# A change to a kernel

A Trainium2 kernel in raw Bass. Each change is traced through the code before it is run; then its result is given, and at the end why.

## The inputs

From the reference program:

~~~python
D_MODEL = 1024
BATCH = 1
SEQ = 256
DEPTH = 1
GRID_W = 64
CTX_LEN = 256
D_MIX = D_MODEL
D_FOURIER = D_MIX // 4
FOURIER_GROUPS = 4
D_FG = D_FOURIER // FOURIER_GROUPS
HEAD_DIM = 64
NA_HEADS = (D_MIX // 2) // HEAD_DIM
D_NA = NA_HEADS * HEAD_DIM
D_CONV = D_MIX - D_FOURIER - D_NA
CONV_WIDTH = 3
D_IN_PROJ = D_FOURIER + 3 * D_NA + 3 * D_CONV
NA_KH = 8
NA_KW = 16
NA_QB = 16
NA_KB = 32
N_GROUPS = 4
EXPERTS_PER_GROUP = 8
N_EXPERTS = N_GROUPS * EXPERTS_PER_GROUP
TOP_K = 2
D_EXPERT = 512
EPS = 1e-6
NEG_INF = -1e30
DEPTH_2 = 4
N_HEADS = D_MODEL // HEAD_DIM
SWA_KV_HEADS = max(1, N_HEADS // 8)
N_MIXERS = 3
SB_BLOCK = 128
MOBA_BLOCK = 256
MOBA_TOPK = 3
MOBA_QCHUNK = 16
SWA_WINDOW = 128
ROPE_THETA = 10000.0
D_FF = -(-8 * D_MODEL // (3 * 256)) * 256
_drawn_inputs = setup_inputs
def setup_inputs(seed=0):
    out = dict(first_inputs(seed))
    for name, value in second_inputs(seed + 1).items():
        if name != "x":
            out[name + "_2"] = value
    return out
def setup_inputs(seed=0):
    import zlib
    import numpy as np
    out = dict(_drawn_inputs(seed))
    spreads = {}
    factors = {'norm2': 2.68,
     'rpb': 8.0,
     'b_rg': 8.0,
     'b_re': 5.396,
     'norm_gain_2': 4.065,
     'moba_qk_gain_2': 8.0,
     'swa_qk_gain_2': 8.0,
     'swa_sinks_2': 200.0}
    for name, (base, spread) in spreads.items():
        noise = np.random.default_rng([zlib.crc32(name.encode()), seed]).standard_normal(out[name].shape)
        drawn = base * np.exp(spread * noise) if base else spread * noise
        out[name] = __import__('jax').numpy.asarray(drawn.astype(out[name].dtype))
    for name, factor in factors.items():
        out[name] = (out[name] * factor).astype(out[name].dtype)
    return out
~~~

## The kernel

This version passes the check below. Parts that the changes do not touch are left out, as marked.

~~~python
from contextlib import ExitStack
import numpy as np
import concourse.bass as bass
from concourse import mybir
F32 = mybir.dt.float32
F32R = mybir.dt.float32r
ALU = mybir.AluOpType
ACT = mybir.ActivationFunctionType
AX = mybir.AxisListType
P = 128
D = 1024
KT = D // P
T = 256
# ... lines 14 to 27 left out
FT = DFF // P
GU = FT // 2
MODS = 6 * KT
RING = 3
SLOT = 4096
# ... lines 33 to 57 left out
PHASES = (
    [("ada_head", N_HEAD - 1, SLOT), ("mix", 2, SLOT), ("na", 3 * NA_PAIRS, SLOT), ("out_0", 2, SLOT), ("moe", 3 * E // 2, SLOT)]
    + [ph for i in range(LAYERS) for ph in
       (*((("kv", 1, 3 * KT * P), ("qs", 2, SLOT)) if KINDS[i] == "swa" else ((f"v_{i}", 2, SLOT), (f"qk_{i}", PAIRS // 2, SLOT))),
        (f"out_{i + 1}", 2, SLOT), (f"gu_{i}", GU, SLOT), (f"down_{i}", KT, FT * P))]
)
FIRST = {}
_at = 0
for _name, _n, _ in PHASES:
    FIRST[_name] = _at
    _at += _n
def build(nc, ins, out):
    layers = range(LAYERS)
    ctx = ExitStack()
    with ctx:
        offset = {}
        def sb(name, shape):
            offset[name] = -(-nc.sbuf_base // 32) * 32
            return ctx.enter_context(nc.sbuf_tensor(name, shape, F32))
        def as_parts(name, shape):
            return nc.alloc_sbuf_tensor_at(name + "_parts", shape, F32R, offset=offset[name])
        def sem(name):
            return ctx.enter_context(nc.semaphore(name))
# ... lines 81 to 86 left out
        xsq = sb("xsq", [P, KT, T])
        xn = sb("xn", [P, KT, T])
        hT = sb("hT", [P, KT, T])
        rinv = sb("rinv", [P, T])
        mixT = sb("mixT", [P, KT, T])
        work = sb("work", [P, 3, 4 * 2 * T])
        gact = [sb(f"gact{s}", [P, 2, T]) for s in range(RING)]
# ... lines 94 to 113 left out
        bank = [ctx.enter_context(nc.psum_tensor(f"bank{i}", [P, 512], F32)) for i in range(8)]
# ... lines 115 to 136 left out
        def split_views(ring, xsq, xn, hT, mixT, work, qk, qn, qr, vv):
            v = {"xsq": xsq, "hT": hT}
            v["whi"] = [(xn if f < 2 else mixT)[:, 4 * (f % 2):4 * (f % 2) + 4, :].rearrange("p a (b n) -> p (a b) n", n=P) for f in range(4)]
            v["whd"] = [b[:, 0:P * (hi - lo)] for b, lo, hi in zip(
                (flat(mixT)[:, 0:4 * T], flat(mixT)[:, 4 * T:], flat(vv), flat(work)[:, FT * T:]), parts, parts[1:])]
            v["hid_hi"] = [b[:, :].rearrange("p (t n) -> p t n", t=2) for b in (qk, qn, qr)] + [
                b[:, 2 * c:2 * c + 2, :] for b in (xn, hT) for c in range(4)]
            v["hid"] = flat(work)[:, 0:FT * T].rearrange("p (f t) -> p f t", f=FT)
            v["w_gu"] = lambda n, f: ring[n % RING][:, :].rearrange("p (k n) -> p k n", k=KT)[:, :, f * P:(f + 1) * P]
            v["w_piece"] = lambda n, f: ring[n % RING][:, f * KT * P:(f + 1) * KT * P]
            v["w_down"] = lambda n, f: ring[n % RING][:, parts[f] * P:parts[f + 1] * P]
            return v
        full = split_views(ring, xsq, xn, hT, mixT, work, qk, qn, qr, vv)
        part = split_views([as_parts(f"ring{s}", [P, SLOT]) for s in range(RING)],
# ... lines 151 to 156 stand in the diff
                    nc.alloc_sbuf_tensor_at("w_out_hi1", [P, KT, P], F32R, offset=offset["gact0"])]
        w_out_hi = [t[:, :, :] for t in w_out_hi] + part["whi"][0:2]
        piece_hi = [w_out_hi[1], w_out_hi[0], nc.alloc_sbuf_tensor_at("piece_hi2", [P, KT, P], F32R, offset=offset["qn"])[:, :, :]]
        piece_hi = [b.rearrange("p k n -> p (k n)") for b in piece_hi]
        vv_all = flat(xn).rearrange("p (t d) -> p t d", t=TT)
        htok = flat(xn).rearrange("p (t d) -> p t d", t=TT)
        pos = logit[:, :, 0:E]
        xg = flat(xsq)[:, 0:KT * PACK * CAP].rearrange("p (k n) -> p k n", k=KT)
        pick = flat(mixT)[:, 0:TT * PACK * CAP].rearrange("p (t n) -> p t n", t=TT)
        spread = flat(mixT)[:, T:2 * T].rearrange("p (t n) -> p t n", t=TT)
# ... lines 167 to 177 left out
        landed = [sem(f"landed{s}") for s in range(RING)]
        used = [sem(f"used{s}") for s in range(RING)]
        loaded, const_loaded, rest_loaded, ctx_loaded, x_loaded, bias_loaded, side_loaded, head_loaded, head_used = (
            sem(n) for n in ("loaded", "const_loaded", "rest_loaded", "ctx_loaded", "x_loaded", "bias_loaded", "side_loaded", "head_loaded", "head_used"))
        sq_added = sem("sq_added")
        ms_ready, ms_two = (sem(n) for n in ("ms_ready", "ms_two"))
        side_landed = [sem(f"side_landed{c}") for c in range(3)]
        spare_landed, spare_used, comb_made = sem("spare_landed"), sem("spare_used"), sem("comb_made")
        ada_landed = [sem(f"ada_landed{s}") for s in range(3)]
        ada_used, ada_taken, mods_taken = sem("ada_used"), sem("ada_taken"), sem("mods_taken")
        halves_landed, halves_sum = sem("halves_landed"), sem("halves_sum")
        rows_ready, ada_cols, ada_sum = sem("rows_ready"), sem("ada_cols"), sem("ada_sum")
        silu_done, mods_step, mods_ready = (sem(n) for n in ("silu_done", "mods_step", "mods_ready"))
        sq_ready, ssq_done, ln_ms, rinv_ready, xn_ready, h_ready = (
            sem(n) for n in ("sq_ready", "ssq_done", "ln_ms", "rinv_ready", "xn_ready", "h_ready"))
        y_done, x_done = sem("y_done"), sem("x_done")
        pool_made = sem("pool_made")
        mix_proj, mix_dve, dft_pe, dft_act = (sem(n) for n in ("mix_proj", "mix_dve", "dft_pe", "dft_act"))
        na = {n: sem("na_" + n) for n in (
            "qk_proj", "qk_ready", "v_ready", "scores", "s_ready", "mx", "m_ready", "e_ready", "rs", "p_ready",
            "t_done", "pt_act", "pt_dve", "o_done", "o_ready", "ada_row", "ada_done", "ada_ready")}
        sk = {n: sem("sb_" + n) for n in (
            "qk_proj", "qk_ready", "v_ready", "scores", "zm_ready", "abs", "exp", "ln", "sp_ready", "suffix",
            "w_ready", "a_ready", "o_done", "o_ready")}
        sf = {n: sem("sf_" + n) for n in (
            "qk_proj", "squared", "ssum", "ln", "rinv", "qn_ready", "rope", "rot", "qr_ready", "v_ready", "scores",
            "s_ready", "mx", "m_ready", "sink_in", "e_ready", "rs", "p_ready", "t_done", "pt_act", "pt_dve",
            "o_done", "o_ready")}
        sw = {n: sem("sw_" + n) for n in ("k_proj", "squared", "sin_ready", "k_ready")}
        route_done, route_act, route_step, hot_ready, top_ready, sel_ready, ranked, win_ready = (
            sem(n) for n in ("route_done", "route_act", "route_step", "hot_ready", "top_ready", "sel_ready", "ranked", "win_ready"))
        tok_turned, tok_act, y_sum = (sem(n) for n in ("tok_turned", "tok_act", "y_sum"))
        comb_turned, comb_ready, comb_sel, comb_bc, moe_gu, moe_silu, moe_mul, moe_hid = (
            sem(n) for n in ("comb_turned", "comb_ready", "comb_sel", "comb_bc", "moe_gu", "moe_silu", "moe_mul", "moe_hid"))
        picked, gathered, x_packed, spread_ready, spread_turned, spread_taken, e_silu, e_hidden, e_turned, e_taken, y_taken, y_spread = (
            sem(n) for n in ("picked", "gathered", "x_packed", "spread_ready", "spread_turned", "spread_taken", "e_silu", "e_hidden",
                             "e_turned", "e_taken", "y_taken", "y_spread"))
# ... lines 215 to 221 stand in the diff
            return ring[n % RING]
        def split_count(i, step, down=False):
            return (GU + KT) * i + (GU if down else 0) + step
        def wait_chunk(eng, n, r=0):
            eng.wait_ge(landed[n % RING], 16 * (n // RING + 1) + 16 * r)
        def wait_used(eng, n, r=0):
            eng.wait_ge(used[n % RING], n // RING + 1 + r)
        def steps(eng, lo, hi, body):
            rounds = (hi - lo) // RING
            if rounds >= 2:
# ... lines 232 to 240 left out
        def moe_branches(eng, expert, packed, before=None, last=None, rest=None):
# ... lines 242 to 257 left out
        def wait_expert(eng, c, h, p):
            if h:
                eng.wait_ge(ada_used, SIDE + c + 1 + 3 * p)
            else:
                wait_used(eng, FIRST["moe"] + c, p)
# ... lines 263 to 267 left out
        k_raw = gact[1][:, :, :].rearrange("p a n -> p (a n)")
        kr = gact[0]
# ... lines 270 to 274 left out
        four_heads = (qk[:, :], gact[2][:, :, :].rearrange("p a n -> p (a n)"))
# ... lines 276 to 285 left out
        def group_of(i, part):
            return (0, 0, 1, 3)[part] if i == 0 else 4 * i + part
# ... lines 288 to 321 left out
        def piece_chunk(layer, p):
            return FIRST[f"v_{layer}"] + p // 4 if p < V_PIECES else FIRST[f"qk_{layer}"] + (p - V_PIECES) // 4
# ... lines 324 to 332 left out
        def _(sp):
# ... lines 334 to 340 left out
            for name, count, width in PHASES:
                n0 = FIRST[name]
                def load(step, r):
                    if n0 + step >= RING:
                        wait_used(sp, n0 + step - RING, r)
                    sp.dma_start(slot(n0 + step)[:, 0:width], ins[name][step + RING * r]).then_inc(landed[(n0 + step) % RING], 16)
                if name == "ada_head":
                    for step in range(count):
                        load(step, 0)
                        for dst, src, landed_in in between[step]:
                            sp.dma_start(dst, src).then_inc(landed_in, 16)
# ... lines 352 to 365 left out
                if name == "mix":
                    for dst, src, landed_in in behind:
                        sp.dma_start(dst, src).then_inc(landed_in, 16)
# ... lines 369 to 372 left out
        def _(pool):
            pool.wait_ge(bias_loaded, 16)
            pool.wait_ge(rest_loaded, 16)
            for c in range(TT * NA_HEADS):
                m = nc.gpsimd.tensor_tensor(b16[:, c, :], b16[:, c, :], cst("mask_na"), ALU.add)
# ... lines 378 to 385 left out
            wait_used(pool, FIRST["out_0"] - RING)
# ... lines 387 to 409 left out
        def _(pe):
            mm = nc.tensor.matmul
            def norm(e):
                b = norm_bank(e)
                for k in range(KT):
                    pe.wait_ge(sq_ready, tiles_before(e) + k + 1)
                    m = mm(b[:, 0:T], cst("ones"), xsq[:, k, :], start=k == 0, stop=k == KT - 1)
                m.then_inc(ssq_done, 1)
            def norm_of_sums(e):
                b = norm_bank(e)
                pe.wait_ge(sq_added, (KT - 2) * (e - 4))
                mm(b[:, 0:T], cst("ones"), xsq[:, 0, :], start=True, stop=False)
                pe.wait_ge(sq_ready, tiles_before(e) + KT)
                mm(b[:, 0:T], cst("ones"), xsq[:, KT - 1, :], start=False, stop=True).then_inc(ssq_done, 1)
            def norm_twice():
                pe.wait_ge(pool_made, 2)
                for k in range(KT):
                    pe.wait_ge(sq_ready, KT * 3 + k + 1)
                    a = mm(bank[3][:, 0:T], cst("ones"), xsq[:, k, :], start=k == 0, stop=k == KT - 1)
                    b = mm(bank[2][:, 0:T], norm_sq[:, k, :], xsq[:, k, :], start=k == 0, stop=k == KT - 1)
                a.then_inc(ssq_done, 1)
                b.then_inc(ssq_done, 1)
            def project(dst, w, lo, h, ready=None):
                for k in range(KT):
                    if ready is not None:
                        pe.wait_ge(h_ready, ready + k + 1)
                    m = mm(dst, w[:, k, lo:lo + P], h[:, k, :], start=k == 0, stop=k == KT - 1)
                return m
            def rows(dst, w, lo, n, h, t0=0, t1=TT, ready=None):
                for t in range(t0, t1):
                    for k in range(KT):
                        if ready is not None and t == t0:
                            pe.wait_ge(h_ready, ready + k + 1)
                        m = mm(dst[:, t, :], h[:, k, t * P:(t + 1) * P], w[:, k, lo:lo + n], start=k == 0, stop=k == KT - 1)
                return m
            def split_product(dst, w, x, start, stop, shared=False):
# ... lines 446 to 451 stand in the diff
                g = group_of(i, 3)
                for c in range(2):
                    n = FIRST[f"out_{i + 1}"] + c
                    for f in range(4):
                        if (c, f) == (1, 0):
                            pe.wait_ge(ada_taken, g + 1)
                        pe.wait_ge(attn_lo, out_splits(i) + 4 * c + f + 1)
                        for k in range(KT):
                            if (c, f, k) == (0, 0, KT - 1):
                                if last_output:
                                    last_output()
                                pe.wait_ge(o_low, PAIRS * (i + 1))
                            m = split_product(bank[(4 + 4 * c + f) % 8][:, 0:T], (w_out_hi[f][:, k, :], part["w_gu"](n, f)[:, k, :]),
# ... lines 465 to 468 left out
            def mix_out(d, k0, k1):
                n = FIRST["out_0"] + d // 4
# ... lines 471 to 487 left out
            def four_tiles(dst, c, w):
                for k in range(4):
                    for q in range(4):
                        kk = 4 * (q // 2) + k
                        m = mm(dst[32 * q:32 * q + 32, :], c[:, kk, :], w[:, kk, q % 2 * T:(q % 2 + 1) * T], start=k == 0, stop=k == 3)
                return m
            def ada(n, dst, r=0):
                wait_chunk(pe, n, r)
                four_tiles(dst, c_wide, chunk3(n, 512)).then_inc(used[n % RING], 1)
            def ada_columns(dst, row, c):
                out4 = dst.rearrange("p (h f c) -> p f h c", h=2, f=2)
# ... lines 499 to 501 left out
            def sum_rows(m, dst):
                pe.wait_ge(ada_sum, sums_before(m) + KT)
                for q in range(4):
                    r = mm(dst[32 * q:32 * q + 32, :], cst("ones", 0, 32), ada_buffer(m)[:, q * T:(q + 1) * T], start=True, stop=True)
# ... lines 506 to 527 left out
            n = FIRST["mix"]
            wait_chunk(pe, n)
            rows(bank[0][:, :].rearrange("p (t n) -> p t n", t=TT), chunk3(n, 512), 0, T, hT, ready=0).then_inc(mix_proj, 1)
            project(bank[1][:, 0:T], chunk3(n, 512), 256, hT)
            project(bank[1][:, T:2 * T], chunk3(n, 512), 384, hT).then_inc(used[n % RING], 1)
# ... lines 533 to 537 left out
            project(bank[2][:, 0:T], chunk3(n, 512), 0, hT)
            project(bank[2][:, T:2 * T], chunk3(n, 512), 128, hT).then_inc(mix_proj, 1)
            pe.wait_ge(rinv_ready, 2)
            project(bank[3][:, 0:T], chunk3(n, 512), 256, hT)
            project(bank[3][:, T:2 * T], chunk3(n, 512), 384, hT).then_inc(used[n % RING], 1)
# ... lines 543 to 563 left out
            n0 = FIRST["na"]
            def na_pair(j, first, last):
                s = slot(n0)
                r = j
                if not last:
                    wait_chunk(pe, n0, r)
# ... lines 570 to 579 left out
                    rows(v4[:, 2:4, :], w, 2 * P, P, hcT).then_inc(used[n0 % RING], 1)
# ... lines 581 to 620 left out
            for d in range(6):
                m = mix_out(d, KT - 1, KT)
                if d % 2:
                    m.then_inc(used[FIRST["out_0"] % RING] if d == 3 else y_done, 1)
            for d in range(6, KT):
                mix_out(d, 0, KT).then_inc(used[(FIRST["out_0"] + 1) % RING] if d == 7 else y_done, 1)
# ... lines 627 to 648 left out
            n0 = FIRST["moe"]
            def expert_chunk(c, h, p):
# ... lines 651 to 653 left out
                wait_chunk(pe, n0 + c, p)
# ... lines 655 to 712 left out
            def expert(e, h, p):
                pe.wait_ge(comb_sel, e + 1)
                mm(bank[3][:, 0:T], cst("ones")[0:E, :], comb_e[:, 0:T], start=True, stop=True).then_inc(comb_bc, 1)
                w_gu = [expert_chunk(c, h, p).rearrange("p (k n) -> p k n", k=4) for c in range(2)]
# ... lines 717 to 744 left out
            def rest():
                norm_twice()
                for i in layers:
# ... lines 748 to 910 left out
                    def swa_keys():
                        n = FIRST["kv"]
                        wait_chunk(pe, n)
                        w = chunk3(n, 3 * P)
                        project(bank[0][:, 0:T], w, 0, hT, x0)
                        project(bank[0][:, T:2 * T], w, P, hT).then_inc(sw["k_proj"], 1)
                        rows(bank[1][:, 0:T].rearrange("p (t n) -> p t n", t=TT), w, 2 * P, P, hT).then_inc(used[n % RING], 1)
                        pe.wait_ge(sw["squared"], 1)
                        mm(bank[2][:, :], cst("headones"), xsq[:, 0:2, :], start=True, stop=True).then_inc(sf["ssum"], 1)
                    def swa_query(j, k0, k1):
                        n = FIRST["qs"] + j // 4
# ... lines 922 to 924 left out
                        for k in range(k0, k1):
                            m = mm(bank[j % 2][:, 0:T], w[:, k, j % 4 * P:(j % 4 + 1) * P], hT[:, k, :], start=k == 0, stop=k == KT - 1)
                        if k1 == KT:
                            m.then_inc(used[n % RING] if j % 4 == 3 else sf["qk_proj"], 1)
                    def swa_square_sum(j):
                        pe.wait_ge(sw["squared"], j + 2)
                        mm(bank[2][:, 0:T], cst("headones"), xsq[:, 0, :], start=True, stop=True).then_inc(sf["ssum"], 1)
# ... lines 932 to 991 left out
                    else:
                        moba()
                    pe.wait_ge(o_low, PAIRS * (i + 1) - 1)
                    out_proj(i, {"sb": lambda: sb_output(PAIRS - 1), "swa": lambda: swa_values(PAIRS - 1), "moba": lambda: moba_output(PAIRS - 1)}[KINDS[i]])
                    if i + 1 in layers:
                        pe.wait_ge(x_done, KT * (2 + 2 * i) + 4)
                        group_rows(group_of(i + 1, 0), "ffn", 0, 1)
                    norm_of_sums(5 + 2 * i)
                    if i + 1 in layers:
                        group_rows(group_of(i + 1, 0), "ffn", 1)
# ... lines 1002 to 1016 stand in the diff
                            pe.wait_ge(w_lo, 4 * split_count(i, 0) + f + 1)
# ... lines 1018 to 1025 stand in the diff
                    for step in range(RING):
# ... lines 1027 to 1033 stand in the diff
                    def down(step, r):
                        n = n1 + step
                        if step >= RING - 1:
                            pe.wait_ge(x_done, KT * (3 + 2 * i) + step - (RING - 1) + RING * r)
                        b = bank[5 + step % RING]
                        for f in range(4):
                            pe.wait_ge(w_lo, 4 * split_count(i, step, True) + f + 1 + 4 * RING * r)
                            for k in range(parts[f], parts[f + 1]):
                                if step == 0:
                                    pe.wait_ge(f_lo, GU * i + k // 2 + 1)
                                at = (k - parts[f]) * P
                                m = split_product(b[:, 0:T], (part["whd"][f][:, at:at + P], part["w_down"](n, f)[:, at:at + P]),
                                                  (part["hid_hi"][k // 2][:, k % 2, :], part["hid"][:, k, :]), k == 0, k == FT - 1)
                            m.then_inc(tile_done if f < 3 else used[n % RING], 1)
# ... lines 1048 to 1052 left out
        def _(act):
            A = nc.scalar.activation
# ... lines 1055 to 1058 left out
            def silu_tables():
                nc.scalar.preload_act_table(ACT.Silu)
            def norm(e, src, ready, out_t, g, shift, between=None, high=None, early=None, middle=None, mods=2):
                for k in range(KT):
# ... lines 1063 to 1066 left out
                    A(xsq[:, k, :], src[:, k, :], ACT.Square).then_inc(sq_ready, 1)
# ... lines 1068 to 1070 left out
                A(lnms, norm_bank(e)[:, 0:T], ACT.Ln, scale=1.0 / D, bias=cst("eps")).then_inc(ln_ms, 1)
                act.wait_ge(ln_ms, e + 1)
                A(rinv[:, :], lnms, ACT.Exp, scale=-0.5).then_inc(rinv_ready, 1)
                act.wait_ge(mods_ready, mods)
                for k in range(KT):
# ... lines 1076 to 1078 left out
                    if high is not None:
                        A(part["xsq"][:, k, :], xn[:, k, :], ACT.Identity, bias=shift(k)).then_inc(h_hi, 1)
                    else:
                        A(out_t[:, k, :], xn[:, k, :], ACT.Identity, scale=g(k), bias=shift(k)).then_inc(h_ready, 1)
            act.wait_ge(loaded, 16)
            A(c_wide[:, :, :].rearrange("p k (r c) -> p k r c", c=2),
              vc("c").rearrange("p (k c) -> p k c", c=2).unsqueeze(2).broadcast_to([P, KT, 16, 2]), ACT.Silu).then_inc(silu_done, 1)
            A(c2_wide[:, :, :], vc("c2").unsqueeze(2).broadcast_to([P, KT, 32]), ACT.Silu)
# ... lines 1087 to 1097 left out
            def squares(src):
                for k in range(KT):
                    A(xsq[:, k, :], src[:, k, :], ACT.Square).then_inc(sq_ready, 1)
            def inverse(e):
                act.wait_ge(ssq_done, e + 1)
                A(qn[:, T:2 * T], bank[3][:, 0:T], ACT.Ln, scale=1.0 / D, bias=cst("eps")).then_inc(ln_ms, 1)
                act.wait_ge(ln_ms, e + 1)
                A(rinv2[e], qn[:, T:2 * T], ACT.Exp, scale=-0.5).then_inc(rinv_ready, 1)
            def modulated(e, dst, g, shift):
                for k in range(KT):
                    act.wait_ge(xn_ready, KT * e + k + 1)
                    A(dst[:, k, :], xn[:, k, :], ACT.Identity, scale=g(k), bias=shift(k)).then_inc(h_ready, 1)
# ... lines 1110 to 1114 left out
            modulated(0, hT, gcol(0), scol(mod, 0))
# ... lines 1116 to 1122 left out
            copy(gact[0][:, :, :], bank[2][:, :].rearrange("p (t n) -> p t n", t=2)).then_inc(dft_act, 1)
# ... lines 1124 to 1132 left out
            def na_pair(j, first, last):
                if not first:
                    act.wait_ge(na["m_ready"], j)
                    for c in range(4):
                        m = A(prob[:, c, :], soft[:, c, :], ACT.Exp, bias=stat[:, 1, c:c + 1], accum_out=stat[:, 2, c:c + 1])
# ... lines 1138 to 1166 left out
            A(rt[:, 4, :, 0:G], rt[:, 0, :, 0:G], ACT.Exp).then_inc(route_act, 1)
            act.wait_ge(top_ready, 1)
            A(small[:, 8, :], small[:, 7, :], ACT.Exp).then_inc(route_act, 1)
            act.wait_ge(ada_used, 3)
            copy(row_out(2), four_of(group_bank("norm2", 2))).then_inc(rows_ready, 1)
            n0 = FIRST["moe"]
            def pack(p, first=False, last=False):
                for h in range(PACK):
                    e = PACK * p + h
                    wait_expert(act, 1, h, p)
                    A(ge, bank[0][:, 0:P], ACT.Silu).then_inc(e_silu, 1)
# ... lines 1178 to 1183 left out
            def expert(e, h, p):
                for f in range(FT_E):
# ... lines 1186 to 1189 left out
                    A(gact[f % 3][:, 0, :], bank[f % 3][:, 0:T], ACT.Silu).then_inc(moe_silu, 1)
# ... lines 1191 to 1202 left out
            for k in range(KT):
# ... lines 1204 to 1206 left out
                A(xsq[:, k, :], xT[:, k, :], ACT.Square).then_inc(sq_ready, 1)
            act.wait_ge(ssq_done, 5)
            A(ln_two, bank[3][:, 0:T], ACT.Ln, scale=1.0 / D, bias=cst("eps")).then_inc(ln_ms, 1)
            act.wait_ge(ln_ms, 4)
            A(ms_inv, ln_two, ACT.Exp, scale=-1.0).then_inc(ms_ready, 1)
            A(rinv[:, :], ln_two, ACT.Exp, scale=-0.5).then_inc(rinv_ready, 1)
            act.wait_ge(ms_two, 1)
            A(u_two, u_two, ACT.Ln, scale=1.0 / D, bias=cst("eps")).then_inc(ln_ms, 1)
            act.wait_ge(ln_ms, 5)
            A(r_two, u_two, ACT.Exp, scale=-0.5).then_inc(rinv_ready, 1)
            for k in range(KT):
                act.wait_ge(xn_ready, KT * 3 + k + 1)
                A(part["xsq"][:, k, :], xn[:, k, :], ACT.Identity, bias=mod[:, k:k + 1]).then_inc(h_hi, 1)
            for i in layers:
# ... lines 1221 to 1230 left out
                def cast_out(c, f):
# ... lines 1232 to 1234 left out
                    copy(w_out_hi[f], full["w_gu"](n, f)).then_inc(attn_hi, 1)
                def sb():
# ... lines 1237 to 1241 left out
                    for j in range(PAIRS + 1):
                        if j >= 1:
                            act.wait_ge(sk["zm_ready"], base + j)
                            A(lne, soft_l[:, 0:2, 0:TRI], ACT.Abs).then_inc(sk["abs"], 1)
                            act.wait_ge(sk["abs"], base + j)
                            A(lne, lne, ACT.Exp, scale=-1.0).then_inc(sk["exp"], 1)
                            act.wait_ge(sk["exp"], base + j)
                            A(lne, lne, ACT.Ln, bias=1.0).then_inc(sk["ln"], 1)
# ... lines 1250 to 1265 left out
                        if j >= 1:
                            act.wait_ge(sk["w_ready"], base + j)
                            A(probT_l[:, :, 0:TRI], prob_l[:, 2:4, 0:TRI], ACT.Exp).then_inc(sk["a_ready"], 1)
# ... lines 1269 to 1272 left out
                def moba_square(g, x):
                    wait_piece_used(act, i, V_PIECES + 4 * g + 2 * x + 1)
                    A(four_sq, bank[x][:, :], ACT.Square).then_inc(sf["squared"], 1)
                def moba_inverse(g, x):
                    act.wait_ge(sf["ssum"], 2 * g + x + 1)
                    A(four_rinv[x], bank[2][:, x * T:(x + 1) * T], ACT.Ln, scale=1.0 / HD, bias=cst("eps")).then_inc(sf["ln"], 1)
                    act.wait_ge(sf["ln"], 2 * g + x + 1)
                    A(four_rinv[x], four_rinv[x], ACT.Exp, scale=-0.5).then_inc(sf["rinv"], 1)
# ... lines 1281 to 1338 left out
                def swa_inverse(n, cols, dst_ln, dst):
                    act.wait_ge(sf["ssum"], base + n)
                    A(dst_ln, cols, ACT.Ln, scale=1.0 / HD, bias=cst("eps")).then_inc(sf["ln"], 1)
                    act.wait_ge(sf["ln"], base + n)
                    A(dst, dst_ln, ACT.Exp, scale=-0.5).then_inc(sf["rinv"], 1)
                def swa_raw(j):
                    if j % 4 == 3:
                        wait_used(act, FIRST["qs"] + j // 4)
# ... lines 1347 to 1349 left out
                    A(xsq[:, 0, :], bank[j % 2][:, 0:T], ACT.Square).then_inc(sw["squared"], 1)
                def swa_exp(j):
                    act.wait_ge(sf["m_ready"], base + j + 1)
                    for h in range(2):
                        for q, cols in enumerate((slice(0, P), slice(P, TRI))):
                            c = 2 * h + q
                            A(prob_l[:, h, cols], soft_l[:, h, cols], ACT.Exp, bias=stat[:, 1, c:c + 1], accum_out=stat[:, 2, c:c + 1])
                    act.wait_ge(sf["sink_in"], j + 1)
                    A(stat[:, 5, :], stat[:, 4, :], ACT.Exp).then_inc(sf["e_ready"], 1)
                def swa():
                    act.wait_ge(sw["k_proj"], 1)
                    copy(k_raw, bank[0][:, :])
                    A(xsq[:, 0:2, :], pair_of(bank[0]), ACT.Square).then_inc(sw["squared"], 1)
# ... lines 1363 to 1391 left out
                for f in range(4):
                    if f < 3:
                        act.wait_ge(y_done, 3 + 6 * i + f + 1)
                    else:
                        wait_used(act, FIRST[f"out_{i + 1}"])
                    cast_out(1, f)
                n0 = FIRST[f"gu_{i}"]
                n1 = FIRST[f"down_{i}"]
                def split(step, r, f, down=False):
                    n = (n1 if down else n0) + step
                    if down and step == 0 and f < 2:
                        if f == 0:
                            act.wait_ge(tile_done, 3 * split_count(i, GU))
                        else:
                            wait_used(act, n - 1)
                    elif (down or step) and f < 3:
                        act.wait_ge(tile_done, 3 * split_count(i, step - 1, down) + f + 1 + 3 * RING * r)
                    elif down or step:
                        wait_used(act, n - 1, r)
                    elif f < 2:
                        act.wait_ge(y_done, 3 + 6 * i + 3 + f + 1)
                    else:
                        wait_used(act, n0 - 1)
                    if not down and step == 1 and f < 2:
                        act.wait_ge(h_lo, split_norms(i, True) + KT)
# ... lines 1417 to 1424 stand in the diff
                        if f == 2:
                            silu(step - 1, r)
                        split(step, r, f)
                wait_chunk(act, n0)
                split(0, 0, 0)
                norm(5 + 2 * i, xT, (x_done, KT * (2 + 2 * i), 1), hT, gcol(2), scol(mod, 3 * KT), lambda: split(0, 0, 2), early=lambda: split(0, 0, 1), high=True, mods=4 + 2 * i)
                split(0, 0, 3)
                if i + 1 in layers:
                    group_out(group_of(i + 1, 0), "ffn")
                silu_tables()
                for step in range(1, RING):
                    gate_up(step, 0)
                steps(act, RING, GU, gate_up)
                def hidden(p):
                    act.wait_ge(ffn_hid, GU * i + p + 1)
                    copy(part["hid_hi"][p], hid[:, 2 * p:2 * p + 2, :]).then_inc(f_hi, 1)
                for p in range(3):
                    hidden(p)
                wait_chunk(act, n1)
                split(0, 0, 0, True)
                silu(GU - 1, 0)
                if i + 1 in layers:
                    log_exp_tables()
                for p in range(3, GU):
                    hidden(p)
                    if p == 4:
                        split(0, 0, 1, True)
                    if p == 6:
                        for f in range(2, 4):
                            split(0, 0, f, True)
                def down(step, r):
                    wait_chunk(act, n1 + step, r)
                    for f in range(4):
                        split(step, r, f, True)
# ... lines 1459 to 1464 left out
        def _(dve):
# ... lines 1466 to 1481 left out
            def split_tiles(before, shift, scaled, middle=None):
                for k in range(3):
                    scaled(k).then_inc(xn_ready, 1)
                for k in range(KT):
                    dve.wait_ge(h_hi, before + k + 1)
                    V.scalar_tensor_tensor(part["hT"][:, k, :], xn[:, k, :], mod[:, shift + k:shift + k + 1], part["xsq"][:, k, :].bitcast(F32),
                                           ALU.add, ALU.subtract).then_inc(h_lo, 1)
# ... lines 1489 to 1493 left out
            def update(c, f, n, a, g):
# ... lines 1495 to 1499 left out
                V.scalar_tensor_tensor(xT[:, d, :], bank[(4 + d) % 8][:, 0:T], mod[:, g * KT + d:g * KT + d + 1], xT[:, d, :],
                                       ALU.mult, ALU.add).then_inc(x_done, 1)
            def add_squares(e, k0, k1):
                for k in range(k0, k1):
# ... lines 1504 to 1506 left out
                    V.tensor_tensor(xsq[:, 0, :], xsq[:, 0, :], xsq[:, k, :], ALU.add).then_inc(sq_added, 1)
# ... lines 1508 to 1523 left out
            then(V.tensor_tensor(mod[:, 0:2 * KT], m2[:, :, 0], vc("b_ada", 0, 2 * KT), ALU.add), "mods")
            then(V.tensor_tensor(modc[:, :], m2[:, :, 1], vc("b_ada", 0, 2 * KT), ALU.add), "mods")
            V.scalar_tensor_tensor(gain[:, 0, :], mod[:, KT:2 * KT], 1.0, vc("norm1"), ALU.add, ALU.mult)
            V.scalar_tensor_tensor(gain[:, 1, :], modc[:, KT:2 * KT], 1.0, vc("norm1"), ALU.add, ALU.mult).then_inc(mods_ready, 1)
            normalise_in(1, ctxT)
            n = FIRST["mix"] + 1
            wait_used(dve, n)
            dve.wait_ge(dft_act, 2)
            ch, cv = gact[1], gact[2]
            then(V.tensor_tensor(ch[:, :, :], gact[0][:, :, :], bank[3][:, :].rearrange("p (t n) -> p t n", t=2), ALU.mult), "mods")
            for f in range(2):
                tap = [vc("w_conv", 3 * f + t, 1) for t in range(3)]
                then(V.tensor_scalar(cv[:, f, :], ch[:, f, :], tap[1], None, ALU.mult), "mods")
                then(V.scalar_tensor_tensor(cv[:, f, 1:T], ch[:, f, 0:T - 1], tap[0], cv[:, f, 1:T], ALU.mult, ALU.add), "mods")
# ... lines 1538 to 1542 left out
            def na_pair(j, first, last):
                if not first:
# ... lines 1545 to 1551 left out
                    V.tensor_reduce(stat[:, 0, :], soft[:, :, :], AX.X, ALU.max).then_inc(na["mx"], 1)
# ... lines 1553 to 1564 left out
                if not last:
                    wait_used(dve, FIRST["na"] + 1, j)
                    V.tensor_copy(ada_rows[:, 0, :], bank[2][:, 0:T])
                    wait_used(dve, FIRST["na"] + 2, j)
# ... lines 1569 to 1571 left out
                    wait_used(dve, FIRST["na"], j)
                    V.tensor_copy(vv[:, :, :], bank[1][:, :].rearrange("p (t n) -> p t n", t=4)).then_inc(na["v_ready"], 1)
                    dve.wait_ge(na["ada_done"], j + 1)
                    V.tensor_tensor(mod[:, bass.ds(2 * KT + 8 * j, 8)], bank[2][:, 0:8],
                                    vec[:, bass.ds(VEC["b_ada"][0] + 2 * KT + 8 * j, 8)], ALU.add).then_inc(na["ada_ready"], 1)
# ... lines 1577 to 1582 left out
            V.scalar_tensor_tensor(gain[:, 2, :], mod[:, 4 * KT:5 * KT], 1.0, vc("norm2"), ALU.add, ALU.mult).then_inc(mods_ready, 1)
            for d, (b, at) in enumerate(((0, 0), (0, T), (2, 0), (2, T), (1, 0), (1, T), (6, 0), (7, 0))):
                if d == 2 or d == 7:
                    wait_used(dve, FIRST["out_0"] + d // 4)
                elif d in (0, 4, 6):
                    dve.wait_ge(y_done, d // 2 if d else 1)
                V.scalar_tensor_tensor(xT[:, d, :], bank[b][:, at:at + T], mod[:, 2 * KT + d:2 * KT + d + 1], xT[:, d, :],
                                       ALU.mult, ALU.add).then_inc(x_done, 1)
            def take_mods(g):
# ... lines 1592 to 1594 left out
                V.tensor_tensor(mod[:, lo:lo + n], halves[:, 0, 0:n], halves[:, 1, 0:n], ALU.add).then_inc(halves_sum, 1)
                dve.wait_ge(halves_sum, g + 1)
                V.tensor_tensor(mod[:, lo:lo + n], mod[:, lo:lo + n], vc("b_ada2", MODS * i + lo, n), ALU.add).then_inc(mods_taken, 1)
                dve.wait_ge(mods_taken, g + 1)
                if g == 0 or chunks[0] % 6 == 3:
                    half = (chunks[-1] - 3) // 6 % 2
                    at = 3 * KT * half + KT
                    V.scalar_tensor_tensor(gain[:, 2 * half, :], mod[:, at:at + KT], 1.0, vc("gains2", (2 * i + half) * KT, KT),
                                           ALU.add, ALU.mult).then_inc(mods_ready, 1)
# ... lines 1604 to 1642 left out
            V.tensor_tensor(R(2), R(7), R(9), ALU.add).then_inc(sel_ready, 1)
# ... lines 1644 to 1666 left out
            V.tensor_tensor(comb[:, :, :], R(10), R(11), ALU.add).then_inc(comb_made, 1)
            dve.wait_ge(comb_made, 1)
            n0 = FIRST["moe"]
# ... lines 1670 to 1693 left out
            def expert(e, h, p):
                V.tensor_scalar(comb_e[:, :], combT[:, :], const[0:E, bass.ds(CONST["ident"][0] + e, 1)], None,
                                ALU.mult).then_inc(comb_sel, 1)
                for f in range(FT_E):
                    dve.wait_ge(moe_silu, 4 * e + f + 1)
                    V.tensor_tensor(gact[f % 3][:, 1, :], gact[f % 3][:, 0, :], bank[f % 3][:, T:2 * T], ALU.mult).then_inc(moe_mul, 1)
# ... lines 1700 to 1706 left out
                    V.tensor_tensor(hid[:, f, :], gact[f % 3][:, 1, :], bank[3][:, 0:T], ALU.mult).then_inc(moe_hid, 1)
            moe_branches(dve, expert, packed, take_comb)
            dve.wait_ge(ada_used, LATE)
            for d in range(KT):
                V.scalar_tensor_tensor(xT[:, d, :], bank[4 + d // 2][:, (d % 2) * T:(d % 2 + 1) * T],
                                       mod[:, 5 * KT + d:5 * KT + d + 1], xT[:, d, :], ALU.mult, ALU.add).then_inc(x_done, 1)
# ... lines 1713 to 1715 left out
            def low_piece(i, p):
                dve.wait_ge(attn_hi, piece_splits(i) + p + 1)
                n = piece_chunk(i, p)
                V.tensor_tensor(part["w_piece"](n, p % 4), full["w_piece"](n, p % 4), piece_hi[p % 3].bitcast(F32), ALU.subtract).then_inc(attn_lo, 1)
# ... lines 1720 to 1729 left out
            for i in layers:
# ... lines 1731 to 1738 left out
                    V.tensor_tensor(part["w_gu"](n, f), full["w_gu"](n, f), w_out_hi[f][:, :, :].bitcast(F32),
                                    ALU.subtract).then_inc(attn_lo, 1)
# ... lines 1741 to 1747 left out
                def sb():
# ... lines 1749 to 1754 left out
                    for j in range(PAIRS + 1):
                        if j >= 1:
# ... lines 1757 to 1767 left out
                            V.scalar_tensor_tensor(soft_l[:, 2:4, 0:TRI], soft_l[:, 0:2, 0:TRI], 0.0, prob_l[:, 0:2, 0:TRI],
                                                   ALU.max, ALU.add).then_inc(sk["sp_ready"], 1)
# ... lines 1770 to 1791 left out
                def moba_rope(g, x):
# ... lines 1793 to 1805 left out
                    V.tensor_tensor(four_heads[x][:, T:2 * T], four_norm[:, T:2 * T], four_sin[:, 0:T], ALU.add).then_inc(sf["qr_ready"], 1)
                def moba_maxima(j):
# ... lines 1808 to 1814 left out
                    V.tensor_reduce(stat[:, 4 * r, 1:4:2], soft_l[:, 2 * r:2 * r + 2, P:TRI], AX.X, ALU.max).then_inc(sf["mx"], 1)
# ... lines 1816 to 1873 left out
                def swa_turned(j):
# ... lines 1875 to 1878 left out
                    V.tensor_tensor(qr[:, 0:T], xn[:, 4, :], xn[:, 6, :], ALU.add).then_inc(sf["qr_ready"], 1)
                def swa_maxima(j):
                    dve.wait_ge(sf["scores"], base + j + 1)
                    for h in range(2):
                        m = V.scalar_tensor_tensor(soft_l[:, h, 0:TRI], bank[4 + h][:, 0:TRI], SCALE, cst("mask_swa"), ALU.mult, ALU.add)
                    m.then_inc(sf["s_ready"], 1)
                    dve.wait_ge(sf["s_ready"], base + j + 1)
                    V.tensor_reduce(stat[:, 6, 0:4:2], soft_l[:, 0:2, 0:P], AX.X, ALU.max)
                    V.tensor_reduce(stat[:, 6, 1:4:2], soft_l[:, 0:2, P:TRI], AX.X, ALU.max).then_inc(sf["mx"], 1)
# ... lines 1888 to 1892 left out
                def swa_scale(j):
                    dve.wait_ge(sf["e_ready"], base + j + 1)
                    V.tensor_tensor(stat[:, 7, :], stat[:, 2, :], stat[:, 5, :], ALU.add).then_inc(sf["rs"], 1)
# ... lines 1896 to 1902 left out
                def swa():
# ... lines 1904 to 1911 left out
                    wait_used(dve, FIRST["kv"])
# ... lines 1913 to 1918 left out
                    V.tensor_tensor(kr[:, :, :], xn[:, 4:6, :], xn[:, 6:8, :], ALU.add).then_inc(sw["k_ready"], 1)
# ... lines 1920 to 1949 left out
                def first_low(f):
                    dve.wait_ge(w_hi, 4 * split_count(i, 0) + f + 1)
                    n = FIRST[f"gu_{i}"]
                    V.tensor_tensor(part["w_gu"](n, f), full["w_gu"](n, f), w_out_hi[f].bitcast(F32), ALU.subtract).then_inc(w_lo, 1)
                for c in range(2):
                    for f in range(4):
                        if (c, f) == (1, 3):
                            take_mods(group_of(i, 3))
                        update(c, f, FIRST[f"out_{i + 1}"] + c, 1 + i, 2)
# ... lines 1959 to 1961 left out
                            first_low(0)
                            add_squares(5 + 2 * i, 1, 4)
                        if (c, f) == (1, 2):
                            first_low(1)
                            add_squares(5 + 2 * i, 4, KT - 1)
                def split(step, r, f, down=False):
                    dve.wait_ge(w_hi, 4 * split_count(i, step, down) + f + 1 + 4 * RING * r)
                    n = FIRST[f"down_{i}" if down else f"gu_{i}"] + step
                    if down:
                        m = V.tensor_tensor(part["w_down"](n, f), full["w_down"](n, f), part["whd"][f].bitcast(F32), ALU.subtract)
# ... lines 1972 to 1987 stand in the diff
                if i + 1 not in layers:
# ... lines 1989 to 1999 stand in the diff
                def hidden(p):
# ... lines 2001 to 2010 stand in the diff
                        split(0, 0, 1, True)
                    if p == 6:
                        for f in range(2, 4):
                            split(0, 0, f, True)
                def gated(step, r):
                    wait_used(dve, FIRST[f"down_{i}"] + step, r)
                    d = step + RING * r
                    x = xT[:, bass.ds(d, 1), :]
                    V.scalar_tensor_tensor(x, bank[5 + step % RING][:, 0:T].unsqueeze(1), mod[:, bass.ds(5 * KT + d, 1)], x,
                                           ALU.mult, ALU.add).then_inc(x_done, 1)
                def down(step, r):
                    for f in range(4):
                        if f == 2:
                            gated(step - 1, r)
                        split(step, r, f, True)
# ... lines 2026 to 2159 left out
~~~

## The check

Each version is built for the chip and then run in the instruction-level simulator with its race detector on. The run must end, and the outputs must be finite and agree with the reference within bounds. A version can fail by a data race, a semaphore race, a deadlock, NaN or inf, wrong values, a read of memory that it has not written, or a refusal by the build. The simulator fills memory that was never written with NaN and refuses most reads of bytes that still belong to an earlier tile. The race detector takes semaphore waits and drains, with what follows from them, as order. Queue order serves between TensorE's matmuls and transposes, except in the row-tile case below; on another engine it does not order a compute instruction's write after an earlier compute instruction's read, whatever the distance. It also counts as data races, when nothing orders them, two engines on one PSUM bank and 32-partition quadrant, reads included; two matmuls from different row tiles of one tiling mode into one bank and quadrant; and two Pool instructions in which different Q7 cores both read or both write the same 16 partitions, the cores being counted from each operand's start partition. A wait on an engine's compute instruction covers its earlier compute instructions. Most reads of SBUF or PSUM bytes last written under another tensor's name are refused, padding included.

## Change 1, to the kernel above

~~~diff
--- before.py
+++ after.py
@@ -151,6 +151,8 @@
                            *(as_parts(n, [P, KT, T]) for n in ("xsq", "xn", "hT", "mixT")), as_parts("work", [P, 3, 4 * 2 * T]),
                            *(as_parts(n, [P, 2 * T]) for n in ("qk", "qn", "qr")), as_parts("vv", [P, 4, P]))
         hid = full["hid"]
+        h_parts = nc.alloc_sbuf_tensor_at("h_parts", [P, 3, KT, T], F32R, offset=offset["xsq"])
+        part["xsq"], part["hT"] = h_parts[:, 0, :, :], h_parts[:, 2, :, :]
         mix_hi = nc.alloc_sbuf_tensor_at("mix_hi", [P, KT, T], F32R, offset=offset["work"] + 4 * 4096)
         mix_lo = nc.alloc_sbuf_tensor_at("mix_lo", [P, KT, T], F32R, offset=offset["mixT"])
         w_out_hi = [nc.alloc_sbuf_tensor_at("w_out_hi0", [P, KT, P], F32R, offset=offset["const_sb"] + 4 * CONST["dft"][0]),
@@ -215,7 +217,7 @@
         attn_hi, attn_lo, o_low, piece_used = (sem(n) for n in ("attn_hi", "attn_lo", "o_low", "piece_used"))
         w_hi, w_lo, h_hi, h_lo, f_hi, f_lo, tile_done = (
             sem(n) for n in ("w_hi", "w_lo", "h_hi", "h_lo", "f_hi", "f_lo", "tile_done"))
-        ffn_silu, ffn_hid = sem("ffn_silu"), sem("ffn_hid")
+        ffn_silu, ffn_hid, gu_sum = sem("ffn_silu"), sem("ffn_hid"), sem("gu_sum")
         stored = sem("stored")
         block = ctx.enter_context(nc.Block())
         def slot(n):
@@ -446,6 +448,9 @@
                 for a, b in ((0, 0), (0, 1), (1, 0)):
                     m = mm(dst, w[a], x[b], start=start and (a, b) == (0, 0), stop=stop and a == 1, skip_group_check=shared)
                 return m
+            def wide_product(dst, w, k, start, stop):
+                mm(dst[:, :], w[0], h_parts[:, 0:3:2, k, :], start=start, stop=False)
+                return mm(dst[:, 0:T], w[1], h_parts[:, 0, k, :], start=False, stop=stop)
             def chunk3(n, cols):
                 return slot(n)[:, 0:KT * cols].rearrange("p (k n) -> p k n", k=KT)
             def out_proj(i, last_output=None):
@@ -1002,15 +1007,12 @@
                     n0 = FIRST[f"gu_{i}"]
                     def gate_up(step, r):
                         n = n0 + step
-                        s = step % RING
-                        if step >= RING:
-                            pe.wait_ge(ffn_hid, GU * i + step - (RING - 1) + RING * r)
                         for f in range(2 if step == 0 else 0, 4):
+                            if step > 0:
+                                pe.wait_ge(gu_sum, 4 * (GU * i + step - 1) + f + 1 + 4 * RING * r)
                             pe.wait_ge(w_lo, 4 * split_count(i, step) + f + 1 + 4 * RING * r)
                             for k in range(KT):
-                                dst = bank[2 * s + f // 2][:, f % 2 * T:(f % 2 + 1) * T]
-                                m = split_product(dst, (part["whi"][f][:, k, :], part["w_gu"](n, f)[:, k, :]), (part["xsq"][:, k, :], part["hT"][:, k, :]),
-                                                  k == 0, k == KT - 1)
+                                m = wide_product(bank[f], (part["whi"][f][:, k, :], part["w_gu"](n, f)[:, k, :]), k, k == 0, k == KT - 1)
                             m.then_inc(tile_done if f < 3 else used[n % RING], 1)
                     def first_gate_up():
                         for f in range(2):
@@ -1018,8 +1020,7 @@
                         for k in range(KT):
                             pe.wait_ge(h_lo, split_norms(i, True) + k + 1)
                             for f in range(2):
-                                m = split_product(bank[0][:, f * T:(f + 1) * T], (w_out_hi[f][:, k, :], part["w_gu"](n0, f)[:, k, :]),
-                                                  (part["xsq"][:, k, :], part["hT"][:, k, :]), (k, f) == (0, 0), k == KT - 1, True)
+                                m = wide_product(bank[f], (w_out_hi[f][:, k, :], part["w_gu"](n0, f)[:, k, :]), k, k == 0, k == KT - 1)
                                 if k == KT - 1:
                                     m.then_inc(tile_done, 1)
                     first_gate_up()
@@ -1027,7 +1028,7 @@
                         gate_up(step, 0)
                     steps(pe, RING, GU, gate_up)
                     if i + 1 in layers:
-                        pe.wait_ge(ffn_hid, GU * i + GU - 1)
+                        pe.wait_ge(gu_sum, 4 * (GU * i + GU - 1) + 1)
                         pe.wait_ge(ada_taken, group_of(i + 1, 1))
                         group_rows(group_of(i + 1, 1), "down")
                     n1 = FIRST[f"down_{i}"]
@@ -1417,8 +1418,8 @@
                     copy(w_out_hi[f] if not down and step == 0 and f < 2 else (part["whd"] if down else part["whi"])[f], (full["w_down"] if down else full["w_gu"])(n, f)).then_inc(w_hi, 1)
                 def silu(step, r):
                     s = step % RING
-                    wait_used(act, n0 + step, r)
-                    A(gact[s][:, :, :], bank[2 * s][:, :].rearrange("p (t n) -> p t n", t=2), ACT.Silu).then_inc(ffn_silu, 1)
+                    act.wait_ge(gu_sum, 4 * (GU * i + step) + 2 + 4 * RING * r)
+                    A(gact[s][:, :, :], gact[s][:, :, :], ACT.Silu).then_inc(ffn_silu, 1)
                 def gate_up(step, r):
                     wait_chunk(act, n0 + step, r)
                     for f in range(4):
@@ -1972,16 +1973,22 @@
                     else:
                         m = V.tensor_tensor(part["w_gu"](n, f), full["w_gu"](n, f), part["whi"][f].bitcast(F32), ALU.subtract)
                     m.then_inc(w_lo, 1)
-                def product(step, r):
-                    s = step % RING
-                    dve.wait_ge(ffn_silu, GU * i + step + 1 + RING * r)
-                    V.tensor_tensor(hid[:, bass.ds(2 * step + 2 * RING * r, 2), :], gact[s][:, :, :],
-                                    bank[2 * s + 1][:, :].rearrange("p (t n) -> p t n", t=2), ALU.mult).then_inc(ffn_hid, 1)
-                def gate_up(step, r):
+                def gather_halves(step, f):
+                    if f < 3:
+                        dve.wait_ge(tile_done, 3 * split_count(i, step) + (2 if step == 0 and f == 0 else f + 1))
+                    else:
+                        wait_used(dve, FIRST[f"gu_{i}"] + step)
+                    V.tensor_reduce(gact[step % RING][:, f, :] if f < 2 else hid[:, 2 * step + f - 2, :],
+                                    bank[f][:, :].rearrange("p (n t) -> p t n", n=2), AX.X, ALU.add).then_inc(gu_sum, 1)
+                def product(step):
+                    dve.wait_ge(ffn_silu, GU * i + step + 1)
+                    two = hid[:, 2 * step:2 * step + 2, :]
+                    V.tensor_tensor(two, gact[step % RING][:, :, :], two, ALU.mult).then_inc(ffn_hid, 1)
+                def gate_up(step):
                     for f in range(4):
-                        if f == 2:
-                            product(step - 1, r)
-                        split(step, r, f)
+                        gather_halves(step - 1, f)
+                        split(step, 0, f)
+                    product(step - 1)
                 if i + 1 in layers:
                     split(0, 0, 2)
                 normalise_split(5 + 2 * i, split_norms(i, True), 2, 3 * KT)
@@ -1989,11 +1996,11 @@
                     split(0, 0, 2)
                 split(0, 0, 3)
                 for step in range(1, RING):
-                    gate_up(step, 0)
+                    gate_up(step)
                     if step == 2 and i + 1 in layers:
                         take_mods(group_of(i + 1, 0))
                 for step in range(RING, GU):
-                    gate_up(step, 0)
+                    gate_up(step)
                     if i + 1 in layers and step < RING + 6:
                         half = (step - RING) % 2
                         sum_chunk(12 * (i + 1) + 3 + (step - RING) // 2, 4 * half, 4 * half + 4)
@@ -2001,10 +2008,12 @@
                     dve.wait_ge(f_hi, GU * i + p + 1)
                     two = slice(2 * p, 2 * p + 2)
                     V.tensor_tensor(part["hid"][:, two, :], hid[:, two, :], part["hid_hi"][p].bitcast(F32), ALU.subtract).then_inc(f_lo, 1)
-                for p in range(3):
-                    hidden(p)
+                for f in range(3):
+                    gather_halves(GU - 1, f)
+                    hidden(f)
+                gather_halves(GU - 1, 3)
                 split(0, 0, 0, True)
-                product(GU - 1, 0)
+                product(GU - 1)
                 for p in range(3, GU):
                     hidden(p)
                     if p == 4:
~~~

### Trace

1. The hunks, in diff order:
 - `h_parts`, F32R `[P, 3, KT, T]`, is laid at `offset["xsq"]`. `part["xsq"]` and `part["hT"]` become its planes 0 and 2.
 - Semaphore `gu_sum` is new.
 - `wide_product` uses a 512-column output, plus a second matmul on columns 0:T.
 - PE `gate_up` and `first_gate_up` move from `bank[2*s + f//2]` to `bank[f]`. The `ffn_hid` waits, in `gate_up` and before `group_rows(..., "down")`, move to `gu_sum`.
 - ACT `silu` works in place on `gact[s]` after `gu_sum`.
 - DVE gains `gather_halves`, which adds the halves of a bank into `gact` or `hid`. `product` becomes SBUF only.
 - The DVE driver interleaves gathers, splits, products and the tail.

2. Does `h_parts` really overlay the three buffers? Each of `xsq`, `xn`, `hT` is KT*T*4 = 8192 bytes per partition, a multiple of 32, and they are allocated one after another. Planes 0, 1, 2 therefore start at +0, +8192 and +16384. `h_parts[:, 0:3:2, k, :]` takes planes 0 and 2 and leaves out plane 1, where `whi[0:2]` lies. Names: ACT writes `part["xsq"]`, and DVE writes `part["hT"]` and reads `part["xsq"]` through the same dictionary, so all of these go under `h_parts`. `hid_hi` keeps the older view of hT, and its writer and readers use that one view. The names agree.

3. Is the product right? `w[0]` multiplies [h_hi | h_lo] into 512 fp32 columns, one 2 KiB bank. `w[1]` multiplies h_hi into columns 0:T. Adding the halves gives hi*hi + lo*hi + hi*lo, the former three terms. At k=0 the wide matmul has start=True over the whole bank, and the narrow one accumulates on set bits. Columns T:2T never get stop=True; the Trainium skill's PSUM page says the last flag has no observable effect on hardware. What the check does with it is not shown. In `first_gate_up` f=0 and f=1 now have separate banks, so neither start clears the other.

4. Banks on PE. Step 1, f=0 waits `gu_sum` >= 4*(11i+0)+1, the gather of step 0, f=0. Step 5, f=2 waits 4*(11i+4)+3. Step 10, f=3 waits 4*(11i+9)+4. In the rolled loop 4*RING*r adds 12 per round, four gathers for each of three steps. Each wait matches the gather that emptied that bank. At step 0 banks 1, 2 and 3 are new for this early point. `out_proj` with c=1 used banks 0..3, and their DVE updates precede the normalisation whose `h_lo` PE waits for. The "ffn" group rows begin after four updates of banks 4..7, with banks 0..3 still pending, so their bank is not among 0..3. The "down" rows wait for the gather of bank 0; `group_bank` itself is left out.

5. Layout of the results: formerly f=0,1 were the gate and f=2,3 the up half. Now f<2 goes to `gact[..][:, f, :]` and f>=2 to `hid[:, 2*step + f - 2, :]`, which gives chunks 0,1 at step 0 and 20,21 at step 10. The view `p (n t) -> p t n` reduces n=2 innermost and leaves T elements. One PSUM input and fp32 output are legal for VectorE.

6. Does `gact[0]` collide with `w_out_hi1`, laid at the same offset and 4096 bytes long, over 2048-byte buffers? The gather at step 0, f=0 waits `tile_done` for 2 rather than 1, so PE has finished reading both first weights. The DVE read in `first_low(1)` is covered through `w_lo`, PE and that `tile_done`. This one is handled.

7. Reuse of `gact[s]` three steps on: gather(4, 0) writes `gact[1]` after product(1) read it on DVE. The gather waits for PE step 4, which waited `w_lo` and `gu_sum` from DVE instructions later than product(1). A wait covers earlier instructions, so the write after read is ordered.

8. ACT `silu(step)` waits for `4 * (GU * i + step) + 2`: the gathers f=0 and f=1, exactly the two slices of `gact[s]` it reads. `product` then waits `ffn_silu` for its value, so the gate operand is ordered.

9. What orders the other operand of `product`? `two = hid[:, 2*step:2*step+2, :]` was written by gathers f=2 and f=3 on DVE. First trip, `gate_up(1)`: gather(0,0), split(1,0), gather(0,1), split(1,1), gather(0,2), split(1,2), gather(0,3), split(1,3), product(0). At i=0 the last two gathers raise `gu_sum` to 3 and 4. The only wait of product(0) is `dve.wait_ge(ffn_silu, GU * i + step + 1)` = 1, and that silu needs only `gu_sum` >= 2. It says nothing of 3 or 4.

10. Could split(1,3) between them carry the order? It waits `w_hi` for step 1, f=3. That copy on ACT waits `wait_used(act, n - 1)`, the finished PE matmuls of step 0. Those matmuls come before gather(0,3) and do not wait for it. Split(1,2) waits a copy gated by `tile_done` of step 0, f=2, likewise before the gather. PE does wait `gu_sum` 3 and 4 for step 1, but DVE waits on no result of those matmuls before product(0). No path returns to DVE.

11. A middle trip, step 5: product(4) waits `ffn_silu` 5, backed by `gu_sum` 18; the hid gathers raise 19 and 20. Last: gather(10,3), split(0,0,0,True), product(10). The down copy for f=0 waits `tile_done` up to 3*11 = 33, PE again; `silu(10)` waits `gu_sum` 42, while the hid gathers give 43 and 44. The gap is the same on every trip.

12. Does DVE queue order suffice? The Trainium skill's VectorE page says the pipeline drain does not make a same-engine read after write safe and that a semaphore is needed. It also reports that one intervening op hid the effect in its measurement, and split(1,3) is such an op. The check's detector, however, takes order from waits and explicit drains and, among compute instructions of one engine, grants queue order only to TensorE's matmuls and transposes, the row-tile case apart. No drain is printed between them, and no wait that reaches gathers f=2 and f=3. The second write of the product over the same bytes lacks the edge too.

13. Deadlock: gathers wait only on PE. PE step s waits gathers of s-1, which stand earlier in the DVE stream. In the tail `hidden(0..2)` needs early `ffn_hid` values only. Nothing cycles.

14. Weighing: the overlays, banks and counts hold. The read of `hid` in `product`, just after two DVE gathers wrote it and with no wait on `gu_sum` +4, is unordered in every layer from step 0 on. It is met on any schedule. The unstopped half-bank is a lesser uncertainty. The forecast is a data race on `hid`.

Verdict before the run: it fails with a data race (chance of passing: 10 in 100).

### Result

The version failed with a data race.

~~~text
RaceCondition: Single-core race (core 0)
READ(work) without proper synchronization with prior op WRITE(work) which is DVE instruction #533, but this READ is only synchronized with DVE instructions through #531.
Prior Instruction I-21278 : DVE TensorReduce wait:S[tile_done]>=3 out=[dt.float32@work_set:[[6144, 128], [1, 256]]] in=[dt.float32@bank2_set:[[512, 128], [1, 256], [256, 2]]] op=AluOpType.add axis=AxisListType.X  update:S[gu_sum]++1
Current Instruction I-21286 : DVE TensorTensor wait:S[ffn_silu]>=1 out=[dt.float32@work_set:[[6144, 128], [1, 512]]] in=[dt.float32@gact0_set:[[512, 128], [1, 512]], dt.float32@work_set:[[6144, 128], [1, 512]]] op=AluOpType.mult  update:S[ffn_hid]++1
~~~

## Trying a fix

Step 9 found this. DVE #533 is the gather with `tile_done` >= 3; the read of `work` waits only `ffn_silu` >= 1, reaching #531. `product` must also wait for all four gathers of its step; placing the wait there serves every caller.

~~~diff
--- before.py
+++ after.py
@@ -1983,4 +1983,5 @@
                 def product(step):
                     dve.wait_ge(ffn_silu, GU * i + step + 1)
+                    dve.wait_ge(gu_sum, 4 * (GU * i + step) + 4)
                     two = hid[:, 2 * step:2 * step + 2, :]
                     V.tensor_tensor(two, gact[step % RING][:, :, :], two, ALU.mult).then_inc(ffn_hid, 1)
~~~

The fourth `gu_sum` increment of a step comes from its f=3 gather, so both writes of `hid` precede the product, including step 10 in the tail. All four gathers stand earlier in the DVE stream and depend on PE, so no cycle appears; later increments follow the wait. The remaining risk is a fault hidden behind the first: the left-out bank choice of the "down" rows or the early release of ACT in the tail. Neither shows a clear fault, so a pass is likelier. Chance of passing: 77 in 100.

The patched version passed the check.

The pass confirms that the wait for the fourth gather closes the reported read, and that no further fault hid behind it in the check; the patched version was not run on a chip. It cures the fault: the product needs all four gathers, so no needed overlap and no part of the change is given up. The one wait inside `product` serves the printed loops and the tail alike.

## Why change 1 failed

The deciding rule is the check's: among compute instructions of one engine, queue order counts only between TensorE's matmuls and transposes, the row-tile case apart, so a DVE read of what an earlier DVE instruction wrote needs a wait that reaches the writer, or a drain between the two.

In the kernel before the change, `product` took its second operand from PSUM after PE had finished, so no DVE instruction had written that operand.

The VectorE page wants a semaphore for a same-engine read after write, yet measured one intervening DVE op as removing the stale read. At least one `split` stands between here, so harm on a chip is unclear.

The trace in hindsight. The forecast was right: steps 9 and 10 decided it, and step 11 carried the same gap to the later trips.

Step 4 rested in part on the left-out `group_bank`. The pass of the patched version settles, for the check only, step 3's doubt about the columns without a stop flag, the overlay of step 2 and the banks of step 4.

To carry over. When a change makes one DVE instruction write an operand that a later DVE instruction reads, and no drain stands between them, compare the count behind the waits before the reader with the count raised by the last writer; of DVE's own work, a wait through another engine covers only what that engine had waited for, directly or through further engines.
